# A change to a kernel

A Trainium2 kernel in Tile for eight cores. Each change is traced through the code before it is run; then its result is given, and at the end why.

## The inputs

From the reference program:

~~~python
D_MODEL = 1024
BATCH = 1
SEQ = 1024
DEPTH = 1
FOX_HEADS = 8
FOX_HEAD_DIM = 64
FOX_WIDTH = FOX_HEADS * FOX_HEAD_DIM
Q_BLOCK = 128
FORGET_BIAS_INIT = 5.0
GMLP_GROUPS = 8
GMLP_GROUP_DIM = 64
GMLP_WIDTH = GMLP_GROUPS * GMLP_GROUP_DIM
GMLP_CHUNK = 128
N_EXPERTS = 32
TOP_K = 4
D_FF = D_MODEL
SWIGLU_LIMIT = 7.0
SWIGLU_ALPHA = 1.702
MOE_BLOCK = 128
PLE_DIM = 256
LN_EPS = 1e-5
DEEPNORM_ALPHA = (2.0 * DEPTH) ** 0.25
DEEPNORM_BETA = (8.0 * DEPTH) ** -0.25
OFF_Q = 0
OFF_K = OFF_Q + FOX_WIDTH
OFF_V = OFF_K + FOX_WIDTH
OFF_F = OFF_V + FOX_WIDTH
OFF_U = OFF_F + FOX_HEADS
OFF_GV = OFF_U + GMLP_WIDTH
OFF_GA = OFF_GV + GMLP_WIDTH
OFF_GB = OFF_GA + D_MODEL
D_IN_PROJ = OFF_GB + D_MODEL
SPLIT_POINTS = (OFF_K, OFF_V, OFF_F, OFF_U, OFF_GV, OFF_GA, OFF_GB)
kernel_name = 'hybrid_fox_gmlp_moe_block'
_first_inputs = setup_float32
_narrow_inputs = setup_float32
~~~

The reference program's inputs, by name, type and shape, before any split over the cores:

~~~text
x: bfloat16 [1, 1024, 1024]
p: bfloat16 [1, 1, 1024, 256]
w_in: bfloat16 [1, 1024, 4616]
b_in: bfloat16 [1, 4616]
gmlp_ln_g: bfloat16 [1, 512]
gmlp_ln_b: bfloat16 [1, 512]
w_spatial: bfloat16 [1, 8, 128, 128]
b_spatial: bfloat16 [1, 8, 128]
w_branch_a: bfloat16 [1, 512, 1024]
w_branch_b: bfloat16 [1, 512, 1024]
w_out: bfloat16 [1, 1024, 1024]
b_out: bfloat16 [1, 1024]
ln1_g: bfloat16 [1, 1024]
ln1_b: bfloat16 [1, 1024]
w_router: bfloat16 [1, 1024, 32]
b_router: bfloat16 [1, 32]
w_gate_up: bfloat16 [1, 32, 1024, 2048]
b_gate_up: bfloat16 [1, 32, 2048]
w_down: bfloat16 [1, 32, 1024, 1024]
b_down: bfloat16 [1, 32, 1024]
ln2_g: bfloat16 [1, 1024]
ln2_b: bfloat16 [1, 1024]
w_ple: bfloat16 [1, 256, 1024]
w_ple_gate: bfloat16 [1, 1024, 1024]
b_ple_gate: bfloat16 [1, 1024]
ln3_g: bfloat16 [1, 1024]
ln3_b: bfloat16 [1, 1024]
~~~

## The kernel

This version passes the check below. Parts that the changes do not touch are left out, as marked.

~~~python
import numpy as np
import ml_dtypes
import concourse.bass as bass
from concourse import mybir
from concourse.kernels.custom_comms.mesh import (tile_mesh_allgather_device, tile_mesh_alltoall_device,
                                                 tile_mesh_reducescatter_device)
from contextlib import ExitStack
ACT = mybir.ActivationFunctionType
OP = mybir.AluOpType
AX = mybir.AxisListType
BF = mybir.dt.bfloat16
F32 = mybir.dt.float32
U32 = mybir.dt.uint32
GROUPS = [list(range(8))]
ALPHA = 2.0 ** 0.25
EPS = 1e-5
C = 256
# ... lines 18 to 27 left out
def kernel(tc, ins, outs):
    nc = tc.nc
    V, S, G, PE, SP = nc.vector, nc.scalar, nc.gpsimd, nc.tensor, nc.sync
# ... lines 31 to 40 left out
    bfc[:, 768:768 + C] = np.arange(C)[None, :]
# ... lines 42 to 44 left out
    fc[:, 0:128] = np.eye(128)
    fc[:, 128:256] = r[:, None] <= r[None, :]
    fc[:, 256:384] = 1.0
    fc[:, 384] = -0.5
    fc[:, 385] = 1024 + r
    fc[:, 386] = 1152 + r
    for j in range(8):
        fc[:, 390 + j * 5] = r
        fc[:, 391 + j * 5] = j
        fc[:, 392 + j * 5] = 1.0
    cf_d = nc.inline_tensor(fc, name="own_cf")
    blk = np.zeros((8, 512), np.float32)
    for g in range(8):
# ... lines 58 to 64 stand in the diff
        wA = ctx.enter_context(tc.sbuf_pool(name="wA", bufs=1, side="right"))
        psum = ctx.enter_context(tc.psum_pool(name="ps", bufs=4))
        def psA(dt=F32):
            return psum.tile([128, 512] if dt == F32 else [128, 1024], dt, tag="A", name="psA", bufs=4)
        def psB():
            return psum.tile([128, 1024], F32, tag="B", name="psB", bufs=2)
        def after(dma, inst, why):
            tc.add_manual_dep(dma.ins, inst.ins.name, mybir.DependencyInfo(mybir.DependencyClass.Sync, mybir.DependencyReason.DATA), reason=why)
        idt = con.tile([128, 128], BF, name="idt")
        SP.dma_start(out=idt[:], in_=id_d[:, :])
        ident = idt[:]
        cb = con.tile([128, 640 + C], BF, name="cb")
        tri, tris, ones = cb[:, 0:128], cb[:, 128:256], cb[:, 256:384]
        maskb, fours, iotab = cb[:, 384:512], cb[:, 512:640], cb[:, 640:640 + C]
        cf = con.tile([128, 430], F32, name="cf")
        identf, trif, onesf, nhalf = cf[:, 0:128], cf[:, 128:256], cf[:, 256:384], cf[:, 384:385]
        blkt = con.tile([8, 512], BF, name="blkt")
        h1 = per.tile([128, 1024], F32, name="h1")
        ple = per.tile([128, 1024], BF, name="ple")
        gT = per.tile([32, 128], BF, name="gT")
        bdn = per.tile([32, 1024], BF, name="bdn")
        brow = per.tile([1, 2048 + 32], BF, name="brow")
        hsend = per.tile([128, 1024], BF, name="hsend")
# ... lines 88 to 93 stand in the diff
        def ln_stats(parts, name, eps, pl):
            st = pl.tile([128, len(parts), 6], F32, name="st" + name)
            for i, a in enumerate(parts):
                V.bn_stats(out=st[:, i, :], in_=a)
            mv = pl.tile([128, 2], F32, name="mv" + name)
            V.bn_aggr(out=mv[:], in_=st[:])
            ve = pl.tile([128, 1], F32, name="ve" + name)
            V.tensor_scalar(out=ve[:], in0=mv[:, 1:2], scalar1=eps, scalar2=None, op0=OP.add)
            rs = pl.tile([128, 1], F32, name="rs" + name)
            G.tensor_tensor(out=rs[:], in0=ve[:], in1=nhalf, op=OP.pow)
            return mv[:, 0:1], rs[:]
        def load_ln(pl, names):
            res = []
            for nme in names:
                lnp[nme] = pl.tile([128, 1024], BF, name=nme)
                res.append(SP.dma_start(out=lnp[nme][:], in_=ins[nme][0].partition_broadcast(128)))
# ... lines 110 to 116 left out
        def transT(src, nk, name, pl, tag=None):
            pt = psA(BF)
            for k in range(nk):
                PE.transpose(pt[:, k * 128:(k + 1) * 128], src[:, k * 128:(k + 1) * 128], ident)
            o = pl.tile([128, nk, 128], BF, name=name)
            ov = o[:].rearrange("p k t -> p (k t)")
            hn = nk * 64
            S.copy(ov[:, hn:2 * hn], pt[:, hn:2 * hn])
            V.tensor_copy(ov[:, 0:hn], pt[:, 0:hn])
            return o
        wg, wu, wd = {}, {}, {}
        def alloc_expert(e, pl, sfx):
            wg[e] = pl.tile([128, 8, 1024], BF, tag="wg" + sfx, name=f"wg{e}")
            wu[e] = pl.tile([128, 8, 1024], BF, tag="wu" + sfx, name=f"wu{e}")
            wd[e] = pl.tile([128, 8, 1024], BF, tag="wd" + sfx, name=f"wd{e}")
        def load_expert(e, halves=2):
# ... lines 133 to 135 left out
            st = 8 // halves
# ... lines 137 to 140 left out
        with ExitStack() as c1:
            p1 = c1.enter_context(tc.sbuf_pool(name="p1", bufs=1))
            wsrc = ins["w_in"][0].rearrange("(k p) c -> p k c", p=128)
            OQ, OK_, OV, OF, OU, OGV, OGA, OGB = 0, 512, 1024, 1536, 1544, 2056, 2568, 3592
            xown = p1.tile([128, 1024], BF, name="xown")
# ... lines 146 to 148 left out
            wa = p1.tile([128, 4, 1024], BF, name="wa")
            wb = p1.tile([128, 4, 1024], BF, name="wb")
            wo = p1.tile([128, 8, 1024], BF, name="wo")
# ... lines 152 to 154 left out
            glng = p1.tile([128, 2, 512], BF, name="glng")
            wr = p1.tile([128, 8, 32], BF, name="wr")
            wple = p1.tile([128, 2, 1024], BF, name="wple")
            pown = p1.tile([128, 256], BF, name="pown")
            lnc = p1.tile([128, 2, 8], BF, name="lnc")
            bgr = p1.tile([64, 128], BF, name="bgr")
            recv1 = p1.tile([128, 8, 384], BF, name="recv1")
            vsb = p1.tile([128, 8, 64], BF, name="vsb")
            fl = p1.tile([128, 8], F32, name="fl")
            qT = p1.tile([67, 1024], BF, name="qT")
            kT = p1.tile([67, 1024], BF, name="kT")
            asend = p1.tile([128, 8, 64], BF, name="asend")
            arecv = p1.tile([128, 8, 64], BF, name="arecv")
            cA = ExitStack()
            pA = cA.enter_context(tc.sbuf_pool(name="pA", bufs=1))
            xT = pA.tile([128, 8, 1024], BF, name="xT")
            win = pA.tile([128, 8, 449], BF, name="win")
            wqk = pA.tile([128, 8, 128], BF, name="wqk")
            send1 = pA.tile([128, 8, 384], BF, name="send1")
            xs = [pA.tile([128, 1024], BF, name=f"x{j}") for j in range(8)]
            def ldx(j):
                SP.dma_start(out=xs[j][:], in_=ins["x"][0, j * 128:(j + 1) * 128, :])
# ... lines 177 to 192 stand in the diff
            SP.dma_start(out=cf[:], in_=cf_d[:, :])
            ldw(0, 64, pid * 64 + OU)
            ldw(64, 64, pid * 64 + OGV)
            ldw(128, 128, pid * 128 + OGA)
            ldw(256, 128, pid * 128 + OGB)
            SP.dma_start(out=ws[:], in_=ins["w_spatial"][0].rearrange("g t s -> t g s"))
            S.dma_start(out=bs[:], in_=ins["b_spatial"][0])
            S.dma_start(out=blkt[:], in_=blk_d[:, :])
            SP.dma_start(out=glng[:, 0, :], in_=ins["gmlp_ln_g"][0].partition_broadcast(128))
            SP.dma_start(out=glng[:, 1, :], in_=ins["gmlp_ln_b"][0].partition_broadcast(128))
            SP.dma_start(out=wb[:], in_=ins["w_branch_b"][0].rearrange("(k p) c -> p k c", p=128))
            SP.dma_start(out=pown[:], in_=ins["p"][0, 0])
            SP.dma_start(out=wple[:], in_=ins["w_ple"][0].rearrange("(k p) c -> p k c", p=128))
            SP.dma_start(out=xown[:], in_=ins["x"][0, bass.ds(pid * 128, 128), :])
            SP.dma_start(out=brow[:, 0:1024], in_=ins["b_out"][0:1, :])
            SP.dma_start(out=brow[:, 1024:2048], in_=ins["b_ple_gate"][0:1, :])
            SP.dma_start(out=brow[:, 2048:2080], in_=ins["b_router"][0:1, :])
            SP.dma_start(out=bgr[:], in_=ins["b_gate_up"][0].rearrange("e (f c) -> (e f) c", c=128))
# ... lines 211 to 216 stand in the diff
            V.memset(qT[64:67, :], 1.0)
            pvf = psB()
            def head_tile(j):
                pt = psA(BF)
                for k in range(8):
                    PE.transpose(pt[:, k * 128:(k + 1) * 128], xs[j][:, k * 128:(k + 1) * 128], ident)
                evac(xT[:, :, j * 128:(j + 1) * 128], pt[:].rearrange("p (k t) -> p k t", k=8))
            def vf_tile(j):
                o = pvf[:, j * 128:j * 128 + 65]
                for k in range(8):
                    PE.matmul(o, lhsT=xT[:, k, j * 128:(j + 1) * 128], rhs=win[:, k, 384:449], start=(k == 0), stop=False)
                PE.matmul(o, lhsT=ones[0:1, :], rhs=bcat[:, 384:449], start=False, stop=True)
            def qk_half(th):
                ps = psA()
                for k in range(8):
                    PE.matmul(ps[:], lhsT=wqk[:, k, :], rhs=xT[:, k, th * 512:(th + 1) * 512], start=(k == 0), stop=(k == 7))
                S.activation(out=qT[0:64, th * 512:(th + 1) * 512], in_=ps[0:64, :], func=ACT.Identity, scale=0.125, bias=bqf[:, 0:1])
                V.tensor_scalar(out=kT[0:64, th * 512:(th + 1) * 512], in0=ps[64:128, :], scalar1=bqf[:, 1:2], scalar2=None, op0=OP.add)
# ... lines 235 to 255 left out
            def ug_tile(j):
                ps = psA()
                for k in range(8):
                    PE.matmul(ps[:, 0:384], lhsT=xT[:, k, j * 128:(j + 1) * 128], rhs=win[:, k, 0:384], start=(k == 0), stop=False)
                PE.matmul(ps[:, 0:384], lhsT=ones[0:1, :], rhs=bcat[:, 0:384], start=False, stop=True)
                sq = pA.tile([128, 128], F32, name="sq", bufs=2)
                th = pA.tile([128, 128], F32, name="th", bufs=2)
                S.activation(out=sq[:], in_=ps[:, 0:128], func=ACT.Square, scale=0.044715 ** 0.5)
                V.scalar_tensor_tensor(out=sq[:], in0=sq[:], scalar=1.0, in1=ps[:, 0:128], op0=OP.add, op1=OP.mult)
                S.activation(out=send1[:, j, 128:384], in_=ps[:, 128:384], func=ACT.Tanh, scale=0.5)
                S.activation(out=th[:], in_=sq[:], func=ACT.Tanh, scale=0.7978845608028654)
                V.scalar_tensor_tensor(out=send1[:, j, 0:128], in0=th[:], scalar=1.0, in1=ps[:, 0:128], op0=OP.add, op1=OP.mult)
            ug_tile(0)
            pc = psA()
            PE.matmul(pc[:, 0:8], lhsT=trif, rhs=spl[:], start=True, stop=False)
            for i in range(7):
                PE.matmul(pc[:, i + 1:8], lhsT=onesf, rhs=spl[:, i:i + 1].to_broadcast([128, 7 - i]), start=False, stop=(i == 6))
            c3 = pA.tile([128, 8, 3], BF, name="c3")
            ct = pA.tile([128, 8], F32, name="ct")
            V.tensor_copy(c3[:, :, 0], pc[:, 0:8])
            V.tensor_tensor(out=ct[:], in0=pc[:, 0:8], in1=c3[:, :, 0], op=OP.subtract)
            V.tensor_copy(c3[:, :, 1], ct[:])
            V.tensor_tensor(out=c3[:, :, 2], in0=ct[:], in1=c3[:, :, 1], op=OP.subtract)
            ug_tile(1)
            pt = psA(BF)
# ... lines 281 to 286 stand in the diff
                ps = psB()
                for c0 in range(0, n, 512):
                    c1_ = min(n, c0 + 512)
                    last = c1_ == n
                    PE.matmul(ps[:, c0:c1_], lhsT=qT[:, t * 128:n], rhs=kT[:, c0:c1_], start=True, stop=not last)
                    if last:
                        PE.matmul(ps[:, t * 128:n], lhsT=ident, rhs=maskb, start=False, stop=True)
                nm = pA.tile([128, 1], F32, name="nm", bufs=2)
                V.reduce_max(out=nm[:], in_=ps[:, 0:n], axis=AX.X, negate=True)
                pb = pA.tile([128, 1024], BF, name="pb", bufs=2)
                rsum = pA.tile([128, 1], F32, name="rsum", bufs=2)
                S.activation(out=pb[:, 0:n], in_=ps[:, 0:n], func=ACT.Exp, bias=nm[:], accum_out=rsum[:])
                st_[t] = (pb, rsum)
            def att_pv(t):
                n = (t + 1) * 128
                pb, rsum = st_.pop(t)
                rinv = pA.tile([128, 1], F32, name="rinv", bufs=2)
                V.reciprocal(rinv[:], rsum[:])
                pt = psA(BF)
                for b in range(t + 1):
                    PE.transpose(pt[:, b * 128:(b + 1) * 128], pb[:, b * 128:(b + 1) * 128], ident)
                ptb = pA.tile([128, 1024], BF, name="ptb", bufs=2)
                evac(ptb[:, 0:n], pt[:, 0:n])
                po = psA()
                for b in range(t + 1):
                    PE.matmul(po[:, 0:64], lhsT=ptb[:, b * 128:(b + 1) * 128], rhs=vsb[:, b, :], start=(b == 0), stop=(b == t))
                return V.tensor_scalar(out=asend[:, t, :], in0=po[:, 0:64], scalar1=rinv[:], scalar2=2.0, op0=OP.mult, op1=OP.mult)
            marks = {}
            att_s(0)
# ... lines 316 to 412 stand in the diff
            ve = pC.tile([128, 1], F32, name="ve1")
# ... lines 414 to 435 stand in the diff
                PE.matmul(pl[:, 0:32], lhsT=h1T[:, k, :], rhs=wrg[:, k, :], start=False, stop=(k == 7))
            lg = pC.tile([128, 32], F32, name="lg")
            V.tensor_copy(lg[:], pl[:, 0:32])
            t8 = pC.tile([128, 8], F32, name="t8")
            V.max(out=t8[:], in_=lg[:])
            nm1 = pC.tile([128, 1], F32, name="nm1")
            V.tensor_scalar(out=nm1[:], in0=t8[:, 0:1], scalar1=-1.0, scalar2=None, op0=OP.mult)
            ex = pC.tile([128, 32], F32, name="ex")
            S.activation(out=ex[:], in_=lg[:], func=ACT.Exp, bias=nm1[:])
            V.tensor_copy(t8[:, 4:8], t8[:, 0:4])
            rep = pC.tile([128, 32], F32, name="rep")
            V.match_replace(out=rep[:], in_to_replace=t8[:], in_values=lg[:], imm_value=-3.0e38)
            mk = pC.tile([128, 32], F32, name="mk")
            V.tensor_tensor(out=mk[:], in0=rep[:], in1=lg[:], op=OP.not_equal)
            mkb = pC.tile([128, 32], BF, name="mkb")
            V.tensor_copy(mkb[:], mk[:])
            pp = psA()
            PE.matmul(pp[:, 0:32], lhsT=tris, rhs=mkb[:], start=True, stop=True)
            PE.matmul(pp[:, 32:64], lhsT=ones, rhs=mkb[:], start=True, stop=True)
            V.tensor_tensor(out=ex[:], in0=ex[:], in1=mk[:], op=OP.mult)
            gs = pC.tile([128, 1], F32, name="gs")
            V.reduce_sum(out=gs[:], in_=ex[:], axis=AX.X)
            V.reciprocal(gs[:], gs[:])
            e4 = lambda ap: ap.rearrange("p (s e) -> p s e", s=8)
            V.tensor_scalar(out=gpk[:, :, 0:4], in0=e4(ex[:]), scalar1=gs[:], scalar2=None, op0=OP.mult)
            rk = pC.tile([128, 32], F32, name="rk")
            V.scalar_tensor_tensor(out=rk[:], in0=pp[:, 0:32], scalar=BIG, in1=mk[:], op0=OP.add, op1=OP.mult)
# ... lines 463 to 473 stand in the diff
            c2i = ExitStack()
            p2 = c2i.enter_context(tc.sbuf_pool(name="p2", bufs=1))
            pfx = [p2.tile([128, 12, 4], F32, name=f"pfx{i}") for i in range(4)]
            for t_ in pfx:
                G.memset(t_[:, 0:4, :], 0.0)
            r5 = p2.tile([128, 8, 4, 5], BF, name="r5")
            G.tensor_copy(r5[:], cf[:, 390:430].rearrange("p (j c) -> p j c", j=8).unsqueeze(2).to_broadcast([128, 8, 4, 5]))
            V.tensor_copy(pfx[0][:, 4:12, :], grecv[:, :, 8:12])
            for i, d in enumerate((1, 2, 4)):
                V.tensor_tensor(out=pfx[i + 1][:, 4:12, :], in0=pfx[i][:, 4:12, :], in1=pfx[i][:, 4 - d:12 - d, :], op=OP.add)
            slot = p2.tile([128, 8, 4], F32, name="slot")
            V.tensor_tensor(out=slot[:], in0=grecv[:, :, 4:8], in1=pfx[3][:, 3:11, :], op=OP.add)
            V.tensor_copy(r5[:, :, :, 3], grecv[:, :, 0:4])
            V.tensor_tensor(out=r5[:, :, :, 4], in0=grecv[:, :, 0:4], in1=r5[:, :, :, 3], op=OP.subtract)
            xg_, gd_, sx_, gl_ = {}, {}, {}, {}
            def route(e, key, pl, eng):
                O = pl.tile([128, 8, C], BF, name="O", bufs=2)
                for j in range(8):
                    eng.tensor_scalar(out=O[:, j, :], in0=iotab, scalar1=slot[:, j, e:e + 1], scalar2=None, op0=OP.is_equal)
                ps = psA()
# ... lines 494 to 500 left out
                ix = pl.tile([128, 2], U32, name="ix", bufs=4)
                V.tensor_copy(ix[:], idf[:])
                xr = pl.tile([128, 2, 1024], BF, name="xr", bufs=2)
                for s in range(2):
                    gd_[key] = G.indirect_dma_start(out=xr[:, s, :], out_offset=None, in_=hdr[:, :], in_offset=bass.IndirectOffsetOnAxis(ap=ix[:, s:s + 1], axis=0))
                sf = pl.tile([128, 2], F32, name="sf", bufs=2)
                V.tensor_scalar(out=sf[:], in0=iv[:, :, 2], scalar1=-1.0, scalar2=1.0, op0=OP.mult, op1=OP.add)
                V.tensor_tensor(out=sf[:], in0=sf[:], in1=cf[:, 385:387], op=OP.mult)
                sx = pl.tile([128, 2], U32, name="sx", bufs=4)
                V.tensor_tensor(out=sx[:], in0=sf[:], in1=idf[:], op=OP.add)
                gl = pl.tile([128, 2], F32, name="gl", bufs=4)
                V.tensor_tensor(out=gl[:], in0=iv[:, :, 3], in1=iv[:, :, 4], op=OP.add)
                xg_[key], sx_[key], gl_[key] = xr, sx, gl
            def fetch(key, pl):
                xr = xg_[key]
                xg = pl.tile([128, 8, C], BF, name="xg", bufs=2)
                for s in range(2):
                    pt = psA(BF)
                    for k in range(8):
                        PE.transpose(pt[:, k * 128:(k + 1) * 128], xr[:, s, k * 128:(k + 1) * 128], ident)
# ... lines 521 to 527 stand in the diff
                    ps = psA()
                    for k in range(8):
                        PE.matmul(ps[:, 0:C], lhsT=wg[we][:, k, f * 128:(f + 1) * 128], rhs=xg[:, k, :], start=(k == 0), stop=(k == 7))
                    for k in range(8):
                        PE.matmul(ps[:, C:2 * C], lhsT=wu[we][:, k, f * 128:(f + 1) * 128], rhs=xg[:, k, :], start=(k == 0), stop=(k == 7))
                    gg = pl.tile([128, C], BF, name="gg", bufs=3)
                    uu = pl.tile([128, C], BF, name="uu", bufs=3)
                    sg = pl.tile([128, C], BF, name="sg", bufs=3)
                    V.tensor_scalar(out=gg[:], in0=ps[:, 0:C], scalar1=bgu[:, e * 16 + f:e * 16 + f + 1], scalar2=7.0, op0=OP.add, op1=OP.min)
                    V.tensor_scalar(out=uu[:], in0=ps[:, C:2 * C], scalar1=bgu[:, e * 16 + 8 + f:e * 16 + 9 + f], scalar2=8.0, op0=OP.add, op1=OP.min)
# ... lines 538 to 605 stand in the diff
~~~

## The check

Each version is built for the chip and then run in the instruction-level simulator with its race detector on. The run must end, and the outputs must be finite and agree with the reference within bounds. A version can fail by a data race, a semaphore race, a deadlock, NaN or inf, wrong values, a read of memory that it has not written, or a refusal by the build. The simulator fills memory that was never written with NaN and refuses most reads of bytes that still belong to an earlier tile. Tile gives a tile its slot at its first write; tiles of one tag take their slots in the order in which the code first writes them, while other ready work may be reordered; a deadlock over slots is found when the kernel is built.

## Change 1, to the kernel above

~~~diff
--- before.py
+++ after.py
@@ -58,7 +58,7 @@
         blk[g, g * 64:(g + 1) * 64] = 1.0
     blk_d = nc.inline_tensor(blk.astype(ml_dtypes.bfloat16), name="own_blk")
     hdr = nc.dram_tensor("own_hdr", [1024, 1024], BF)
-    ydr = nc.dram_tensor("own_ydr", [1024 + C, 1024], BF)
+    ydr = [nc.dram_tensor(f"own_ydr{i}", [1024 + C, 512], BF) for i in range(2)]
     with ExitStack() as ctx:
         con = ctx.enter_context(tc.sbuf_pool(name="con", bufs=1))
         per = ctx.enter_context(tc.sbuf_pool(name="per", bufs=1))
@@ -88,6 +88,7 @@
         gpk = per.tile([128, 8, 12], F32, name="gpk")
         grecv = per.tile([128, 8, 12], F32, name="grecv")
         bgu = per.tile([128, 64], F32, name="bgu")
+        l2c = per.tile([128, 2, 8], BF, name="l2c")
         lnp = {}
         zt = per.tile([128, 1024], BF, name="zt")
         G.memset(zt[:], 0.0)
@@ -177,16 +178,14 @@
             def ldw(o, n, src):
                 SP.dma_start(out=win[:, :, o:o + n], in_=wsrc[:, :, bass.ds(src, n)])
                 S.dma_start(out=bcat[:, o:o + n], in_=ins["b_in"][0:1, bass.ds(src, n)])
-            ldx(0)
-            ldx(1)
+            for j in range(4):
+                ldx(j)
             ldw(384, 64, pid * 64 + OV)
             ldw(448, 1, pid + OF)
-            ldx(2)
             SP.dma_start(out=wqk[:, :, 0:64], in_=wsrc[:, :, bass.ds(pid * 64 + OQ, 64)])
             S.dma_start(out=bqk[:, 0:1], in_=ins["b_in"][0, bass.ds(pid * 64 + OQ, 64)].unsqueeze(1))
             SP.dma_start(out=wqk[:, :, 64:128], in_=wsrc[:, :, bass.ds(pid * 64 + OK_, 64)])
             S.dma_start(out=bqk[:, 1:2], in_=ins["b_in"][0, bass.ds(pid * 64 + OK_, 64)].unsqueeze(1))
-            ldx(3)
             SP.dma_start(out=cb[:], in_=cb_d[:, :])
             for j in range(4, 8):
                 ldx(j)
@@ -211,6 +210,8 @@
             SP.dma_start(out=bdn[:], in_=ins["b_down"][0])
             SP.dma_start(out=wr[:], in_=ins["w_router"][0].rearrange("(k p) c -> p k c", p=128))
             SP.dma_start(out=lnc[:, 0, :], in_=ins["ln1_g"][0].rearrange("(k p) -> p k", p=128))
+            SP.dma_start(out=l2c[:, 0, :], in_=ins["ln2_g"][0].rearrange("(k p) -> p k", p=128))
+            SP.dma_start(out=l2c[:, 1, :], in_=ins["ln2_b"][0].rearrange("(k p) -> p k", p=128))
             SP.dma_start(out=lnc[:, 1, :], in_=ins["ln1_b"][0].rearrange("(k p) -> p k", p=128))
             SP.dma_start(out=wa[:], in_=ins["w_branch_a"][0].rearrange("(k p) c -> p k c", p=128))
             load_ln(p1, ("ln1_g", "ln1_b"))
@@ -281,6 +282,8 @@
             for j in range(8):
                 PE.transpose(pt[0:3, j * 128:(j + 1) * 128], c3[:, j, :], ident)
             V.tensor_copy(kT[64:67, :], pt[0:3, :])
+            ug_tile(2)
+            ug_tile(3)
             st_ = {}
             def att_s(t):
                 n = (t + 1) * 128
@@ -316,97 +319,84 @@
             for t in range(8):
                 if t + 1 < 8:
                     att_s(t + 1)
-                if t < 6:
-                    ug_tile(t + 2)
-                if t == 5:
+                if t < 4:
+                    ug_tile(t + 4)
+                if t == 3:
                     tile_mesh_alltoall_device(tc, recv1[:], send1[:], replica_groups=GROUPS)
                 marks[t] = att_pv(t)
             tile_mesh_alltoall_device(tc, arecv[:], asend[:], replica_groups=GROUPS)
             alloc_expert(0, wA, "A")
-            d_wo = SP.dma_start(out=wo[:], in_=ins["w_out"][0].rearrange("(k p) c -> p k c", p=128))
+            SP.dma_start(out=wo[:], in_=ins["w_out"][0].rearrange("(k p) c -> p k c", p=128))
+            mk2 = p1.tile([128, 1], BF, name="mk2")
+            m_ar = G.tensor_copy(mk2[:], arecv[:, 0, 0:1])
             wl = load_expert(0)
-            cA.close()
-            pC = c1.enter_context(tc.sbuf_pool(name="pC", bufs=1, reuse_waits="tile"))
+            after(wl[0], marks[2], "pace weight load")
+            after(wl[1], marks[2], "pace weight load")
+            for d in wl[2:]:
+                after(d, m_ar, "pace weight load")
+            for i in range(2):
+                zd = SP.dma_start(out=ydr[i][:, :].rearrange("(n p) d -> p n d", p=128), in_=zt[:, 0:512].unsqueeze(1).to_broadcast([128, 10, 512]))
+                after(zd, m_ar, "pace zero fill")
             pt = psA(BF)
             for g in range(8):
                 PE.transpose(pt[:, g * 128:(g + 1) * 128], ws[:, g, :], ident)
             V.tensor_tensor(out=wsT[:], in0=pt[:].rearrange("p (g t) -> p g t", g=8), in1=tri.unsqueeze(1).to_broadcast([128, 8, 128]), op=OP.mult)
-            mu, rs = ln_stats([recv1[:, :, 64:128]], "g", 4 * EPS, pC)
-            vn = pC.tile([128, 8, 64], BF, name="vn")
-            vnf = pC.tile([128, 8, 64], F32, name="vnf")
+            mu, rs = ln_stats([recv1[:, :, 64:128]], "g", 4 * EPS, p1)
+            vn = p1.tile([128, 8, 64], BF, name="vn")
+            vnf = p1.tile([128, 8, 64], F32, name="vnf")
             V.tensor_scalar(out=vnf[:], in0=recv1[:, :, 64:128], scalar1=mu, scalar2=rs, op0=OP.subtract, op1=OP.mult)
             V.tensor_tensor(out=vnf[:], in0=vnf[:], in1=glng[:, 0, :].rearrange("p (g d) -> p g d", g=8), op=OP.mult)
-            m_gm = V.tensor_tensor(out=vn[:], in0=vnf[:], in1=glng[:, 1, :].rearrange("p (g d) -> p g d", g=8), op=OP.add)
+            V.tensor_tensor(out=vn[:], in0=vnf[:], in1=glng[:, 1, :].rearrange("p (g d) -> p g d", g=8), op=OP.add)
             ps = psA()
             PE.matmul(ps[:], lhsT=bs[:], rhs=blkt[:], start=True, stop=False)
             for g in range(8):
                 PE.matmul(ps[:, g * 64:(g + 1) * 64], lhsT=wsT[:, g, :], rhs=vn[:, g, :], start=False, stop=(g == 7))
-            sgu = pC.tile([128, 512], BF, name="sgu")
+            sgu = p1.tile([128, 512], BF, name="sgu")
             V.tensor_tensor(out=sgu[:].rearrange("p (g d) -> p g d", g=8), in0=ps[:].rearrange("p (g d) -> p g d", g=8), in1=recv1[:, :, 0:64], op=OP.mult)
-            sguT = transT(sgu, 4, "sguT", pC)
-            mb = pC.tile([128, 1024], F32, name="mb")
-            mg = pC.tile([128, 1024], BF, name="mg")
-            ma = pC.tile([128, 1024], F32, name="ma")
+            sguT = transT(sgu, 4, "sguT", p1)
+            mb = p1.tile([128, 1024], F32, name="mb")
             for hf in range(2):
                 ps = psA()
                 for k in range(4):
                     PE.matmul(ps[:], lhsT=sguT[:, k, :], rhs=wb[:, k, hf * 512:(hf + 1) * 512], start=(k == 0), stop=(k == 3))
                 V.scalar_tensor_tensor(out=mb[:, hf * 512:(hf + 1) * 512].rearrange("p (r c) -> p r c", r=4), in0=recv1[:, hf * 4:hf * 4 + 4, 256:384], scalar=1.0,
                                        in1=ps[:].rearrange("p (r c) -> p r c", r=4), op0=OP.add, op1=OP.mult)
-            pT = transT(pown, 2, "pT", pC)
-            for hf in range(2):
-                ps = psA()
-                for k in range(2):
-                    PE.matmul(ps[:], lhsT=pT[:, k, :], rhs=wple[:, k, hf * 512:(hf + 1) * 512], start=(k == 0), stop=(k == 1))
-                S.copy(ple[:, hf * 512:(hf + 1) * 512], ps[:])
-            pt = psA(BF)
-            PE.transpose(pt[:, 0:64], bgr[:], ident[0:64, 0:64])
-            V.tensor_copy(bgu[:], pt[:, 0:64])
-            up = bgu[:].rearrange("p (e f) -> p e f", e=4)[:, :, 8:16]
-            V.tensor_scalar(out=up, in0=up, scalar1=1.0, scalar2=None, op0=OP.add)
-            wrf = pC.tile([128, 8, 32], F32, name="wrf")
+            wrf = p1.tile([128, 8, 32], F32, name="wrf")
             G.tensor_copy(wrf[:], wr[:])
-            wrg = pC.tile([128, 8, 32], F32, name="wrg")
-            lncf = pC.tile([128, 2, 8], F32, name="lncf")
+            wrg = p1.tile([128, 8, 32], F32, name="wrg")
+            lncf = p1.tile([128, 2, 8], F32, name="lncf")
             G.tensor_copy(lncf[:], lnc[:])
             G.tensor_tensor(out=wrg[:], in0=wrf[:], in1=lncf[:, 0, :].unsqueeze(2).to_broadcast([128, 8, 32]), op=OP.mult)
-            pr = psA()
-            for k in range(8):
-                PE.matmul(pr[0:1, 0:32], lhsT=lncf[:, 1, k:k + 1], rhs=wrf[:, k, :], start=(k == 0), stop=(k == 7))
-            brf = pC.tile([1, 32], F32, name="brf")
-            V.tensor_tensor(out=brf[:], in0=pr[0:1, 0:32], in1=brow[:, 2048:2080], op=OP.add)
+            cA.close()
+            pC = c1.enter_context(tc.sbuf_pool(name="pC", bufs=1, reuse_waits="tile"))
+            mg = pC.tile([128, 1024], BF, name="mg")
+            ma = pC.tile([128, 1024], F32, name="ma")
             arT = transT(arecv[:].rearrange("p r d -> p (r d)"), 4, "arT", pC)
             mgT = pC.tile([128, 8, 128], BF, name="mgT")
-            m_ar = None
+            pss = []
             for hf in range(2):
                 sl_ = slice(hf * 512, (hf + 1) * 512)
                 ps = psA()
                 for k in range(4):
-                    m_ar = PE.matmul(ps[:], lhsT=arT[:, k, :], rhs=wa[:, k, sl_], start=(k == 0), stop=(k == 3))
+                    PE.matmul(ps[:], lhsT=arT[:, k, :], rhs=wa[:, k, sl_], start=(k == 0), stop=(k == 3))
                 V.scalar_tensor_tensor(out=ma[:, sl_].rearrange("p (r c) -> p r c", r=4), in0=recv1[:, hf * 4:hf * 4 + 4, 128:256], scalar=1.0,
                                        in1=ps[:].rearrange("p (r c) -> p r c", r=4), op0=OP.add, op1=OP.mult)
                 V.tensor_tensor(out=mg[:, sl_], in0=ma[:, sl_], in1=mb[:, sl_], op=OP.add)
-            for d in wl:
-                after(d, m_ar, "pace weight load")
-            zd = SP.dma_start(out=ydr[:, :].rearrange("(n p) d -> p n d", p=128), in_=zt[:].unsqueeze(1).to_broadcast([128, 10, 1024]))
-            after(zd, m_ar, "pace zero fill")
             for hf in range(2):
                 pt = psA(BF)
                 for k in range(4):
                     kk = hf * 4 + k
                     PE.transpose(pt[:, k * 128:(k + 1) * 128], mg[:, kk * 128:(kk + 1) * 128], ident)
                 S.copy(mgT[:, hf * 4:hf * 4 + 4].rearrange("p k t -> p (k t)"), pt[:, 0:512])
-            ps = psB()
-            for hf in range(2):
-                sl_ = slice(hf * 512, (hf + 1) * 512)
-                PE.matmul(ps[:, sl_], lhsT=fours[0:1, :], rhs=brow[:, sl_], start=True, stop=False)
-                for k in range(8):
-                    PE.matmul(ps[:, sl_], lhsT=mgT[:, k, :], rhs=wo[:, k, sl_], start=False, stop=(k == 7))
             hp = pC.tile([128, 1024], F32, name="hp")
             st = pC.tile([128, 2, 6], F32, name="st1")
             for hf in range(2):
                 sl_ = slice(hf * 512, (hf + 1) * 512)
-                V.scalar_tensor_tensor(out=hp[:, sl_], in0=xown[:, sl_], scalar=4 * ALPHA, in1=ps[:, sl_], op0=OP.mult, op1=OP.add)
+                ps = psA()
+                PE.matmul(ps[:], lhsT=fours[0:1, :], rhs=brow[:, sl_], start=True, stop=False)
+                for k in range(8):
+                    PE.matmul(ps[:], lhsT=mgT[:, k, :], rhs=wo[:, k, sl_], start=False, stop=(k == 7))
+                V.scalar_tensor_tensor(out=hp[:, sl_], in0=xown[:, sl_], scalar=4 * ALPHA, in1=ps[:], op0=OP.mult, op1=OP.add)
                 V.bn_stats(out=st[:, hf, :], in_=hp[:, sl_])
             mv = pC.tile([128, 2], F32, name="mv1")
             V.bn_aggr(out=mv[:], in_=st[:])
@@ -414,22 +404,27 @@
             V.tensor_scalar(out=ve[:], in0=mv[:, 1:2], scalar1=16 * EPS, scalar2=None, op0=OP.add)
             rs = pC.tile([128, 1], F32, name="rs1")
             G.tensor_tensor(out=rs[:], in0=ve[:], in1=nhalf, op=OP.pow)
+            t1 = pC.tile([128, 1024], F32, name="t1")
+            V.scalar_tensor_tensor(out=t1[:], in0=hp[:], scalar=mv[:, 0:1], in1=lnp["ln1_g"][:], op0=OP.subtract, op1=OP.mult)
             nb = pC.tile([128, 1], F32, name="nb1")
             V.scalar_tensor_tensor(out=nb[:], in0=mv[:, 0:1], scalar=-1.0, in1=rs[:], op0=OP.mult, op1=OP.mult)
-            S.activation(out=hp[:, 512:1024], in_=hp[:, 512:1024], func=ACT.Identity, scale=rs[:], bias=nb[:])
-            V.tensor_scalar(out=hp[:, 0:512], in0=hp[:, 0:512], scalar1=mv[:, 0:1], scalar2=rs[:], op0=OP.subtract, op1=OP.mult)
+            xh = pC.tile([128, 1024], F32, name="xh")
             h1T = pC.tile([128, 8, 128], F32, name="h1T")
+            for hf in range(2):
+                S.activation(out=xh[:, hf * 512:(hf + 1) * 512], in_=hp[:, hf * 512:(hf + 1) * 512], func=ACT.Identity, scale=rs[:], bias=nb[:])
+            V.scalar_tensor_tensor(out=hsend[:], in0=t1[:], scalar=rs[:], in1=lnp["ln1_b"][:], op0=OP.mult, op1=OP.add)
+            tile_mesh_allgather_device(tc, hdr[:, :], hsend[:], "R p f -> S (R p) f", replica_groups=GROUPS)
             for hf in range(2):
                 pt = psA()
                 for k in range(4):
                     kk = hf * 4 + k
-                    PE.transpose(pt[:, k * 128:(k + 1) * 128], hp[:, kk * 128:(kk + 1) * 128], identf)
+                    PE.transpose(pt[:, k * 128:(k + 1) * 128], xh[:, kk * 128:(kk + 1) * 128], identf)
                 S.copy(h1T[:, hf * 4:hf * 4 + 4, :].rearrange("p k t -> p (k t)"), pt[:])
-            t1 = pC.tile([128, 1024], F32, name="t1")
-            V.tensor_tensor(out=t1[:], in0=hp[:], in1=lnp["ln1_g"][:], op=OP.mult)
-            V.tensor_tensor(out=hsend[:], in0=t1[:], in1=lnp["ln1_b"][:], op=OP.add)
-            tile_mesh_allgather_device(tc, hdr[:, :], hsend[:], "R p f -> S (R p) f", replica_groups=GROUPS)
-            G.tensor_tensor(out=h1[:], in0=t1[:], in1=lnp["ln1_b"][:], op=OP.add)
+            brf = pC.tile([1, 32], F32, name="brf")
+            pr = psA()
+            for k in range(8):
+                PE.matmul(pr[0:1, 0:32], lhsT=lncf[:, 1, k:k + 1], rhs=wrf[:, k, :], start=(k == 0), stop=(k == 7))
+            V.tensor_tensor(out=brf[:], in0=pr[0:1, 0:32], in1=brow[:, 2048:2080], op=OP.add)
             pl = psA()
             PE.matmul(pl[:, 0:32], lhsT=onesf[0:1, :], rhs=brf[:], start=True, stop=False)
             for k in range(8):
@@ -463,11 +458,25 @@
             V.tensor_scalar(out=gpk[:, :, 4:8], in0=e4(rk[:]), scalar1=-BIG, scalar2=None, op0=OP.add)
             V.tensor_copy(gpk[:, :, 8:12], e4(pp[:, 32:64]))
             tile_mesh_alltoall_device(tc, grecv[:], gpk[:], replica_groups=GROUPS)
+            V.scalar_tensor_tensor(out=h1[:], in0=t1[:], scalar=rs[:], in1=lnp["ln1_b"][:], op0=OP.mult, op1=OP.add)
             gb = pC.tile([128, 8, 4], BF, name="gb")
             V.tensor_copy(gb[:], gpk[:, :, 0:4])
             pt = psA(BF)
             PE.transpose(pt[0:32, 0:128], gb[:].rearrange("p s e -> p (s e)"), ident)
             V.tensor_copy(gT[:], pt[0:32, 0:128])
+            pT = transT(pown, 2, "pT", p1)
+            for hf in range(2):
+                ps = psA()
+                for k in range(2):
+                    PE.matmul(ps[:], lhsT=pT[:, k, :], rhs=wple[:, k, hf * 512:(hf + 1) * 512], start=(k == 0), stop=(k == 1))
+                S.copy(ple[:, hf * 512:(hf + 1) * 512], ps[:])
+            pt = psA(BF)
+            PE.transpose(pt[:, 0:64], bgr[:], ident[0:64, 0:64])
+            V.tensor_copy(bgu[:], pt[:, 0:64])
+            up = bgu[:].rearrange("p (e f) -> p e f", e=4)[:, :, 8:16]
+            V.tensor_scalar(out=up, in0=up, scalar1=1.0, scalar2=None, op0=OP.add)
+        wP = ctx.enter_context(tc.sbuf_pool(name="wP", bufs=1, side="right"))
+        wpg = wP.tile([128, 8, 1024], BF, name="wpg")
         wB = ctx.enter_context(tc.sbuf_pool(name="wB", bufs=1, side="right"))
         with ExitStack() as c2:
             p5 = c2.enter_context(tc.sbuf_pool(name="p5", bufs=1))
@@ -521,7 +530,7 @@
                     evac(xg[:, :, s * 128:(s + 1) * 128], pt[:].rearrange("p (k t) -> p k t", k=8))
                 xg_[key] = xg
             fd_ = {}
-            def ffn(e, key, pl, we):
+            def ffn(e, key, pl, we, last=False):
                 xg, sx, gl = xg_[key], sx_[key], gl_[key]
                 hT = pl.tile([128, 8, C], BF, name="hT", bufs=2)
                 for f in range(8):
@@ -538,68 +547,116 @@
                     S.activation(out=sg[:], in_=gg[:], func=ACT.Sigmoid, scale=1.702)
                     V.tensor_tensor(out=gg[:], in0=gg[:], in1=sg[:], op=OP.mult)
                     V.scalar_tensor_tensor(out=hT[:, f], in0=uu[:], scalar=-6.0, in1=gg[:], op0=OP.max, op1=OP.mult)
-                for s in range(2):
-                    y = pl.tile([128, 1024], BF, name="y", bufs=3)
-                    ps = psB()
-                    for hf in range(2):
+                y = [pl.tile([128, 2, 512], BF, name=f"y{s_}", bufs=2) for s_ in range(2)]
+                for hf in range(2):
+                    for s_ in range(2):
+                        ps = psA()
                         for f in range(8):
-                            PE.matmul(ps[:, hf * 512:(hf + 1) * 512], lhsT=hT[:, f, s * 128:(s + 1) * 128], rhs=wd[we][:, f, hf * 512:(hf + 1) * 512], start=(f == 0), stop=(f == 7))
-                        S.activation(out=y[:, hf * 512:(hf + 1) * 512], in_=ps[:, hf * 512:(hf + 1) * 512], func=ACT.Copy, scale=gl[:, s:s + 1])
-                    fd_[key] = G.indirect_dma_start(out=ydr[:, :], out_offset=bass.IndirectOffsetOnAxis(ap=sx[:, s:s + 1], axis=0), in_=y[:], in_offset=None, compute_op=OP.add)
+                            PE.matmul(ps[:], lhsT=hT[:, f, s_ * 128:(s_ + 1) * 128], rhs=wd[we][:, f, hf * 512:(hf + 1) * 512], start=(f == 0), stop=(f == 7))
+                        S.activation(out=y[s_][:, hf], in_=ps[:], func=ACT.Copy, scale=gl[:, s_:s_ + 1])
+                        fd_[key] = G.indirect_dma_start(out=ydr[hf][:, :], out_offset=bass.IndirectOffsetOnAxis(ap=sx[:, s_:s_ + 1], axis=0), in_=y[s_][:, hf, :], in_offset=None, compute_op=OP.add)
+                    if last:
+                        tile_mesh_alltoall_device(tc, yrecv[:, hf], ydr[hf][0:1024, :].rearrange("(s p) f -> p s f", p=128), replica_groups=GROUPS)
             route(0, 0, p2, V)
             route(1, 1, p2, V)
             fetch(0, p2)
             alloc_expert(1, wB, "B")
             for d in load_expert(1):
                 after(d, gd_[1], "pace weight load")
-            wpg = p5.tile([128, 8, 1024], BF, name="wpg")
+            mk3 = p5.tile([128, 1], F32, name="mk3")
+            m_g = G.tensor_copy(mk3[:], grecv[:, 0, 0:1])
+            d = SP.dma_start(out=wpg[:], in_=ins["w_ple_gate"][0].rearrange("(k p) c -> p k c", p=128))
+            after(d, m_g, "pace weight load")
+            l2f = p5.tile([128, 8], F32, name="l2f")
+            V.tensor_copy(l2f[:], l2c[:, 0, :])
+            prow = p5.tile([1, 2, 1024], BF, name="prow")
+            prf = p5.tile([1, 1024], F32, name="prf")
+            for hf in range(2):
+                sl_ = slice(hf * 512, (hf + 1) * 512)
+                ps = psA()
+                for k in range(8):
+                    PE.matmul(ps[0:1, :], lhsT=l2c[:, 1, k:k + 1], rhs=wpg[:, k, sl_], start=(k == 0), stop=(k == 7))
+                V.tensor_tensor(out=prf[:, sl_], in0=ps[0:1, :], in1=brow[:, 1024 + hf * 512:1536 + hf * 512], op=OP.add)
+            V.tensor_copy(prow[:, 0, :], prf[:])
+            V.tensor_tensor(out=prow[:, 1, :], in0=prf[:], in1=prow[:, 0, :], op=OP.subtract)
             h1a = p5.tile([128, 1024], F32, name="h1a")
+            yrecv = p5.tile([128, 2, 8, 512], BF, name="yrecv")
             for hf in range(2):
                 sl_ = slice(hf * 512, (hf + 1) * 512)
                 ps = psA()
                 PE.matmul(ps[:], lhsT=gT[:], rhs=bdn[:, sl_], start=True, stop=True)
                 V.scalar_tensor_tensor(out=h1a[:, sl_], in0=h1[:, sl_], scalar=ALPHA, in1=ps[:], op0=OP.mult, op1=OP.add)
             for e in range(4):
-                ffn(e, e, p2, e)
+                ffn(e, e, p2, e, e == 3)
                 if e + 1 < 4:
                     fetch(e + 1, p2)
                 if e + 2 < 4:
                     route(e + 2, e + 2, p2, V)
                     alloc_expert(e + 2, wA if e % 2 == 0 else wB, "A" if e % 2 == 0 else "B")
                     load_expert(e + 2)
-                if e == 2:
-                    d = SP.dma_start(out=wpg[:], in_=ins["w_ple_gate"][0].rearrange("(k p) c -> p k c", p=128))
-                    after(d, fd_[1], "pace weight load")
+                if e == 1:
                     for d in load_ln(p5, ("ln2_g", "ln2_b", "ln3_g", "ln3_b")):
-                        after(d, fd_[1], "pace weight load")
+                        after(d, gd_[2], "pace weight load")
+                    b2a = p5.tile([128, 1024], F32, name="b2a")
+                    G.tensor_scalar(out=b2a[:], in0=lnp["ln2_b"][:], scalar1=ALPHA, scalar2=None, op0=OP.mult)
+                    for k in range(8):
+                        V.tensor_scalar(out=wpg[:, k, :], in0=wpg[:, k, :], scalar1=l2f[:, k:k + 1], scalar2=None, op0=OP.mult)
             c2i.close()
             p6 = c2.enter_context(tc.sbuf_pool(name="p6", bufs=1, reuse_waits="tile"))
-            yred = p6.tile([128, 1024], BF, name="yred")
-            tile_mesh_reducescatter_device(tc, yred[:], ydr[0:1024, :], "R (S p) f -> S p f", replica_groups=GROUPS)
+            HV = [slice(0, 512), slice(512, 1024)]
             h2 = p6.tile([128, 1024], F32, name="h2")
-            h2b = p6.tile([128, 1024], BF, name="h2b")
-            V.tensor_tensor(out=h2[:], in0=h1a[:], in1=yred[:], op=OP.add)
-            mu, rs = ln_stats([h2[:, 0:512], h2[:, 512:1024]], "2", EPS, p6)
-            V.tensor_scalar(out=h2[:], in0=h2[:], scalar1=mu, scalar2=rs, op0=OP.subtract, op1=OP.mult)
-            V.tensor_tensor(out=h2[:], in0=h2[:], in1=lnp["ln2_g"][:], op=OP.mult)
-            V.tensor_tensor(out=h2b[:], in0=h2[:], in1=lnp["ln2_b"][:], op=OP.add)
-            G.tensor_tensor(out=h2[:], in0=h2[:], in1=lnp["ln2_b"][:], op=OP.add)
-            h2T = transT(h2b, 8, "h2T", p6)
-            osend = p6.tile([128, 1024], BF, name="osend")
-            oall = p6.tile([128, 8, 1024], BF, name="oall")
+            st = p6.tile([128, 2, 6], F32, name="st2")
+            for hf, sl_ in enumerate(HV):
+                ps = psA()
+                for q in range(8):
+                    PE.matmul(ps[:], lhsT=ident, rhs=yrecv[:, hf, q, :], start=(q == 0), stop=(q == 7))
+                V.tensor_tensor(out=h2[:, sl_], in0=h1a[:, sl_], in1=ps[:], op=OP.add)
+                V.bn_stats(out=st[:, hf, :], in_=h2[:, sl_])
+            mv = p6.tile([128, 2], F32, name="mv2")
+            V.bn_aggr(out=mv[:], in_=st[:])
+            ve = p6.tile([128, 1], F32, name="ve2")
+            V.tensor_scalar(out=ve[:], in0=mv[:, 1:2], scalar1=EPS, scalar2=None, op0=OP.add)
+            rs = p6.tile([128, 1], F32, name="rs2")
+            G.tensor_tensor(out=rs[:], in0=ve[:], in1=nhalf, op=OP.pow)
+            nb = p6.tile([128, 2], F32, name="nb2")
+            V.scalar_tensor_tensor(out=nb[:, 0:1], in0=mv[:, 0:1], scalar=-1.0, in1=rs[:], op0=OP.mult, op1=OP.mult)
+            xh = p6.tile([128, 1024], BF, name="xh2")
+            V.tensor_scalar(out=xh[:, HV[0]], in0=h2[:, HV[0]], scalar1=mv[:, 0:1], scalar2=rs[:], op0=OP.subtract, op1=OP.mult)
+            S.activation(out=xh[:, HV[1]], in_=h2[:, HV[1]], func=ACT.Identity, scale=rs[:], bias=nb[:, 0:1])
+            V.tensor_scalar(out=nb[:, 1:2], in0=rs[:], scalar1=ALPHA, scalar2=None, op0=OP.mult)
+            xhT = p6.tile([128, 8, 128], BF, name="xhT")
+            for hf in range(2):
+                pt = psA(BF)
+                for k in range(4):
+                    kk = hf * 4 + k
+                    PE.transpose(pt[:, k * 128:(k + 1) * 128], xh[:, kk * 128:(kk + 1) * 128], ident)
+                S.copy(xhT[:, hf * 4:hf * 4 + 4].rearrange("p k t -> p (k t)"), pt[:, 0:512])
+            w2 = p6.tile([128, 1024], F32, name="w2")
+            V.scalar_tensor_tensor(out=w2[:], in0=h2[:], scalar=mv[:, 0:1], in1=lnp["ln2_g"][:], op0=OP.subtract, op1=OP.mult)
+            V.scalar_tensor_tensor(out=w2[:], in0=w2[:], scalar=nb[:, 1:2], in1=b2a[:], op0=OP.mult, op1=OP.add)
             sgp = p6.tile([128, 1024], F32, name="sgp")
-            for hf in range(2):
-                sl_ = slice(hf * 512, (hf + 1) * 512)
-                ps = psA()
+            st = p6.tile([128, 2, 6], F32, name="st3")
+            for hf, sl_ in enumerate(HV):
+                ps = psA()
+                PE.matmul(ps[:], lhsT=ones[0:1, :], rhs=prow[:, 0, sl_], start=True, stop=False)
+                PE.matmul(ps[:], lhsT=ones[0:1, :], rhs=prow[:, 1, sl_], start=False, stop=False)
                 for k in range(8):
-                    PE.matmul(ps[:], lhsT=h2T[:, k, :], rhs=wpg[:, k, sl_], start=(k == 0), stop=False)
-                PE.matmul(ps[:], lhsT=ones[0:1, :], rhs=brow[:, 1024 + hf * 512:1536 + hf * 512], start=False, stop=True)
+                    PE.matmul(ps[:], lhsT=xhT[:, k, :], rhs=wpg[:, k, sl_], start=False, stop=(k == 7))
                 S.activation(out=sgp[:, sl_], in_=ps[:], func=ACT.Sigmoid)
                 V.tensor_tensor(out=sgp[:, sl_], in0=sgp[:, sl_], in1=ple[:, sl_], op=OP.mult)
-                V.scalar_tensor_tensor(out=h2[:, sl_], in0=h2[:, sl_], scalar=ALPHA, in1=sgp[:, sl_], op0=OP.mult, op1=OP.add)
-            mu, rs = ln_stats([h2[:, 0:512], h2[:, 512:1024]], "3", EPS, p6)
-            V.tensor_scalar(out=h2[:], in0=h2[:], scalar1=mu, scalar2=rs, op0=OP.subtract, op1=OP.mult)
-            V.tensor_tensor(out=h2[:], in0=h2[:], in1=lnp["ln3_g"][:], op=OP.mult)
-            V.tensor_tensor(out=osend[:], in0=h2[:], in1=lnp["ln3_b"][:], op=OP.add)
-            tile_mesh_allgather_device(tc, oall[:], osend[:], "R p f -> S p R f", replica_groups=GROUPS)
-            SP.dma_start(out=out[0].rearrange("(r p) d -> p r d", p=128), in_=oall[:])
+                V.tensor_tensor(out=h2[:, sl_], in0=w2[:, sl_], in1=sgp[:, sl_], op=OP.add)
+                V.bn_stats(out=st[:, hf, :], in_=h2[:, sl_])
+            mv = p6.tile([128, 2], F32, name="mv3")
+            V.bn_aggr(out=mv[:], in_=st[:])
+            ve = p6.tile([128, 1], F32, name="ve3")
+            V.tensor_scalar(out=ve[:], in0=mv[:, 1:2], scalar1=EPS, scalar2=None, op0=OP.add)
+            rs = p6.tile([128, 1], F32, name="rs3")
+            G.tensor_tensor(out=rs[:], in0=ve[:], in1=nhalf, op=OP.pow)
+            osend = p6.tile([128, 2, 512], BF, name="osend")
+            oall = p6.tile([128, 2, 8, 512], BF, name="oall")
+            for hf, sl_ in enumerate(HV):
+                V.scalar_tensor_tensor(out=w2[:, sl_], in0=h2[:, sl_], scalar=mv[:, 0:1], in1=lnp["ln3_g"][:, sl_], op0=OP.subtract, op1=OP.mult)
+            for hf, sl_ in enumerate(HV):
+                V.scalar_tensor_tensor(out=osend[:, hf], in0=w2[:, sl_], scalar=rs[:], in1=lnp["ln3_b"][:, sl_], op0=OP.mult, op1=OP.add)
+                tile_mesh_allgather_device(tc, oall[:, hf], osend[:, hf], "R p f -> S p R f", replica_groups=GROUPS)
+                SP.dma_start(out=out[0].rearrange("(r p) d -> p r d", p=128)[:, :, sl_], in_=oall[:, hf])
~~~

### Trace

1. Hunks, in order.
- `ydr` becomes two DRAM tensors of [1280, 512].
- `l2c` [128,2,8] BF joins `per`.
- The x loads are reordered, and two `l2c` DMAs are added.
- `ug_tile` calls move earlier: 2 and 3 come before attention, then t+4 in the loop. The first alltoall moves to t==3.
- Weight loads are paced by `marks[2]` and `m_ar`, and the zero fill becomes two DMAs.
- The gMLP tiles move from `pC` to `p1`, and `cA.close()` comes later.
- The w_out product uses two `psA` tiles instead of one `psB`.
- LN1 is refactored around `t1`, `xh` and `brf`. `h1`, `ple` and `bgu` move later.
- A new right-side pool `wP` holds `wpg`, under `wB`.
- `ffn` gets `y0`/`y1` tiles, half-width scatters and an alltoall into `yrecv` on the last expert.
- `p5` gains `mk3`, `l2f`, `prow`, `prf`, `yrecv` and `b2a`, and `wpg` is scaled in place.
- The tail has a PE sum over `yrecv`, a folded LN2, LN3, and an output in halves.

2. Send coverage. `ug_tile` now runs for 0 and 1, then 2 and 3, then at t=0..3 for 4, 5, 6, 7. All eight `send1` slices are traced before `if t == 3:` issues the alltoall. Each index appears once. Closed by `ug_tile(t + 4)` with `t < 4`.

3. Pacing edges. `wl[0]` and `wl[1]` wait for `marks[2]`, which is set by `att_pv(2)` before the loads are traced. The rest wait for `m_ar`, a GpSimd copy of `arecv[:, 0, 0:1]`, which needs only the second alltoall. Does any of these producers need expert weights? `att_pv` reads `pb`, `vsb` and PSUM; `arecv` comes from `asend`. No cycle.

4. Zero fill. `"(n p) d -> p n d"` with 1280 = 10·128 matches `[128, 10, 512]`, for each i. Both DMAs precede the accumulating scatters in the trace and touch the same tensors, so Tile orders them.

5. LN1 algebra. `t1` = (hp−mu)·g and `hsend` = t1·rs + b. The router reads `xh` = hp·rs − mu·rs through `wrg` = wr·g, plus `brf` = b·wr + b_router. `h1` is t1·rs + b, written before `h1a` reads it. `ple` and `bgu` are written before `ffn` and the tail read them. Values agree.

6. PSUM tags. `psA` has 4 one-bank slots and `psB` has 2 two-bank slots, so all 8 banks are taken as before. In `ffn`, one `psA` accumulates 8 matmuls and is read by the activation before reuse. In the tail, each half has its own `psA`. No group stays open waiting for a later tile of the tag. `pss = []` is unused.

7. `psA` groups with two bias rows: `prow[:, 0]` has start=True, `prow[:, 1]` has start=False, then k=0..7, with stop at 7. One group, one bank. The Trainium skill's PSUM page requires only the first matmul to clear the bits, and it does so here.

8. LN2 folding. `prow` sums `l2c[:, 1]`·`wpg` + b_ple_gate from the unscaled `wpg`; its matmuls are traced before the in-place `V.tensor_scalar(out=wpg[:, k, :]...` at e==1, so Tile keeps the write after the reads. `xhT` times the scaled `wpg` gives the rest. `w2` = (h2−mu)·g·(rs·ALPHA) + ALPHA·b. Agrees with ALPHA·LN2.

9. Combine. For hf=0 and hf=1 at e=3, both s_ scatters into `ydr[hf]` precede the alltoall in the trace. The view `"(s p) f -> p s f"` gives [128, 8, 512] to match `yrecv[:, hf]`; slot q holds peer q's rows for this core, and the identity matmuls sum them. `yrecv` is created before the expert loop runs. How the mesh helper treats a DRAM source is not printed, so that is not decided here.

10. Late keys. At e==1, `gd_[2]` exists because `route(2, 2, ...)` ran at e=0. `lnp["ln2_b"]` is loaded before `b2a` reads it. `l2f` is written before the scaling. Closed.

11. Space in the first phase. `p1` gains vnf 2048, mb 4096, vn, sgu, sguT, wrf and wrg 1024 each, and pT 512: about 11.8 KB while `pA` is open. A printed estimate before is near 190 KiB (con+per 22.5 KB, wA 49152, p1 about 64 KB, pA about 59 KB), giving near 202 KiB. Hidden allocations prevent an exact total; no finding.

12. Space in the expert phase: do `wA`, `wP`, `wB`, `con`, `per`, `p5` and `p2` fit together? All are open until `c2i.close()`. Bytes per partition:
- Right side: `wg`, `wu`, `wd` are 8·1024·2 = 16384 each; two sets make 98304, plus `wpg` 16384 = 114688.
- `con`: 256 + 1792 + 1720 + 1024 = 4792.
- `per`: h1 4096, ple 2048, gT 256, bdn 2048, brow 4160, hsend 2048, gpk 384, grecv 384, bgu 256, l2c 32, zt 2048 = 17760.
- `p5`: yrecv 2·8·512·2 = 16384, prow 4096, prf 4096, h1a 4096, four LN rows 8192, b2a 4096, mk3 and l2f 36 = 40996. The one-partition `prow` and `prf` still reserve their bytes on every partition.
- `p2`: O, xr, xg and hT are 4096 each with bufs=2, so 32768; gg/uu/sg 9·512 = 4608; y0 and y1 2048 each with bufs=2, so 8192; pfx 768, r5 320, slot 128, small ones about 200 = about 46980.

13. Sum: 114688 + 4792 + 17760 + 40996 + 46980 = 225216 bytes, about 219.9 KiB, before the hidden tiles of `route` and any padding. The Trainium skill's SBUF page gives 224 KiB active and about 208 KiB (212992 bytes) usable after the DMA-descriptor scratch. The kernel does issue GpSimd indirect DMAs, which use that scratch. The excess is about 12 KB.

14. Test against the kernel before. Right side 98304, con+per about 22520, `p5` with wpg 16384 + h1a 4096 + LN 8192 = 28672, `p2` with three y of 2048 about 44930: about 194430, or 190 KiB. That fits, so the method does not contradict the passing version. Growth is yrecv 16384, prow, prf and b2a 4096 each, and y 2048: about 30.7 KB.

15. Can any of it overlap? `prf` dies early, but it is a bufs=1 tile of its own tag in a pool open to the end, so nothing shares its slot. `p6` replaces `p2` only after `c2i.close()`. `wA` is still used by expert 2 and `wB` by expert 3, so neither side gives space back.

16. Weighing. Order, algebra and PSUM close. The expert phase exceeds the usable SBUF by about 12 KB on every schedule and is met at build time, ahead of any run. The remaining doubt is whether the allocator reserves the scratch: under the full 224 KiB the printed total would fit. Forecast: the build refuses the kernel for lack of SBUF space.

Verdict before the run: the build refuses it (chance of passing: 36 in 100).

### Result

The version was refused by the build.

~~~text
ValueError: Not enough space for pool "p2" with 46.3125 kb per partition, max_allocated=0 in MemoryType.SB. There was 33.75 kb per partition left
Pool allocated at kernel.py:533
~~~

## Trying a fix

Steps 12 to 15 found this. Pool `p2` needs 46.3125 KB and 33.75 KB is left, so 12.5625 KB is missing. `yrecv`, 16 KB in `p5`, sets it off. It can take slot `wgA`, which expert 2 frees before expert 3's combine, contrary to step 15.

~~~diff
--- before.py
+++ after.py
@@ -581,5 +581,4 @@
             V.tensor_tensor(out=prow[:, 1, :], in0=prf[:], in1=prow[:, 0, :], op=OP.subtract)
             h1a = p5.tile([128, 1024], F32, name="h1a")
-            yrecv = p5.tile([128, 2, 8, 512], BF, name="yrecv")
             for hf in range(2):
                 sl_ = slice(hf * 512, (hf + 1) * 512)
@@ -588,4 +587,6 @@
                 V.scalar_tensor_tensor(out=h1a[:, sl_], in0=h1[:, sl_], scalar=ALPHA, in1=ps[:], op0=OP.mult, op1=OP.add)
             for e in range(4):
+                if e == 3:
+                    yrecv = wA.tile([128, 2, 8, 512], BF, tag="wgA", name="yrecv")
                 ffn(e, e, p2, e, e == 3)
                 if e + 1 < 4:
~~~

`p5` shrinks by 16 KB, so 49.75 KB is left for the 46.3125 KB of `p2` and the roughly 34.3 KB of `p6`. `yrecv` has exactly the size of `wg2` and waits for its last matmul, which depends on no combine. The remaining risks are the peers' writes into a reused slot, which `oall` already relies on, and the unprinted handling of a DRAM source by the alltoall helper. Chance of passing: 77 in 100.

The patched version passed the check.

The check's pass confirms that the pools now fit and that the reused slot raised no race or deadlock; the patched version was not run on a chip. The patch cures the fault, since the bytes are really shared. It gives up only the separate place of `yrecv`: its first write now waits for expert 2's gate matmuls. `p6`, at roughly 34.3 KB, also gains the room that it needs. `yrecv` is the largest addition but not the only one that matters: `prow`, `prf`, `b2a` and the fourth slot for `y` tiles add 14336 bytes, more than the 12864 that are missing.

## Why change 1 failed

The deciding rule is the allocator's: a pool must fit beside every pool still open, within the roughly 208 KiB per partition that the Trainium skill's SBUF page calls usable. In the kernel before, the reduced result was `yred` in `p6`, opened after `c2i.close()`, so the receiver never stood beside the tiles of `p2`. A shared slot is sound here because Tile orders its next first write after the earlier tile's last read.

On a chip. The build refuses this version, so no program exists and nothing reaches a chip.

The trace in hindsight. The forecast of a refusal was right. Steps 12 and 13 decided it: their excess of 12224 bytes is close to the message's 12864. Step 15 is right that nothing overlaps in this version and that the pools stay open, but it misses that the `wgA` slot is idle once expert 2 is done. Taken from 208 KiB, the counts for the right side, `con`, `per` and `p5` leave 34756 bytes, within 196 of the message's 34560; the message puts `p2` at 47424, about 444 above step 12, likely hidden tiles and padding. The result settles step 16's doubt: the room left fits a limit near 208 KiB, not 224. Steps 9 and 11 left the mesh helper and the first phase open. The patched version changes only where `yrecv` lives and passes, so for the check the first phase fits and the exchange from `ydr` works. Step 14's total for the kernel before, about 194430, agrees with its passing.

To carry over. When a change adds tiles to a pool that stays open beside others, add up all pools open at once against the roughly 208 KiB that the skill's SBUF page calls usable, and check whether a late-written tile could share an already idle slot.
